# A change to a kernel

A Trainium2 kernel in raw Bass. Each change is traced through the code before it is run; then its result is given, and at the end why.

## The inputs

From the reference program:

~~~python
D_MODEL = 1024
BATCH = 1
SEQ = 1024
DEPTH = 2
CTX_LEN = 256
GRID_W = 64
NORM_EPS = 1e-6
MLSTM_WIDTH = 512
MLSTM_HEADS = 4
MLSTM_HEAD_DIM = MLSTM_WIDTH // MLSTM_HEADS
MLSTM_CHUNK = 64
RWKV_WIDTH = 512
RWKV_HEAD_DIM = 64
RWKV_HEADS = RWKV_WIDTH // RWKV_HEAD_DIM
RWKV_DECAY_LORA = 64
RWKV_ICLR_LORA = 64
RWKV_LN_EPS = 64e-5
HGRN_WIDTH = 512
HGRN_HEADS = 4
HGRN_CHUNK = 32
HYENA_WIDTH = 512
HYENA_BANDS = 16
HYENA_POS_DIM = 1 + 2 * HYENA_BANDS
HYENA_FILTER_HIDDEN = 64
HYENA_SIN_FREQ = 1.0
HYENA_FAST_DECAY = 0.3
HYENA_SLOW_DECAY = 1.5
HYENA_TARGET = 1e-2
HYENA_MOD_SHIFT = 0.05
EVEN_SPLITS = (MLSTM_WIDTH,) * 5 + (4 * MLSTM_HEADS,) + (RWKV_WIDTH,) * 4 + (2 * RWKV_DECAY_LORA, 2 * RWKV_ICLR_LORA)
EVEN_IN = sum(EVEN_SPLITS)
ODD_SPLITS = (HGRN_WIDTH,) * 5 + (HYENA_WIDTH,) * 4
ODD_IN = sum(ODD_SPLITS)
MIX_WIDTH_EVEN = MLSTM_WIDTH + RWKV_WIDTH
MIX_WIDTH_ODD = HGRN_WIDTH + HYENA_WIDTH
kernel_name = 'hybrid_mlstm_rwkv7_hgrn2_hyena_dit'
~~~

The reference program's inputs, by name, type and shape:

~~~text
x: float32 [1, 1024, 1024]
c: float32 [1, 1024]
ctx: float32 [1, 256, 1024]
c_ctx: float32 [1024]
l0_norm_g: float32 [1024]
l0_mod_w: float32 [1024, 3072]
l0_mod_b: float32 [3072]
l0_w_in: float32 [1024, 4880]
l0_w_out: float32 [1024, 1024]
l0_mlstm_conv_w: float32 [3, 1024]
l0_mlstm_gate_b: float32 [16]
l0_mlstm_norm_g: float32 [512]
l0_rwkv_mu: float32 [3, 512]
l0_rwkv_w0: float32 [2, 512]
l0_rwkv_w_up: float32 [2, 64, 512]
l0_rwkv_a0: float32 [2, 512]
l0_rwkv_a_up: float32 [2, 64, 512]
l0_rwkv_k_k: float32 [512]
l0_rwkv_k_a: float32 [512]
l0_rwkv_r_k: float32 [8, 64]
l0_rwkv_ln_w: float32 [512]
l0_rwkv_ln_b: float32 [512]
hgrn_lower_bounds: float32 [2, 512]
l1_norm_g: float32 [1024]
l1_mod_w: float32 [1024, 3072]
l1_mod_b: float32 [3072]
l1_w_in: float32 [1024, 4608]
l1_w_out: float32 [1024, 1024]
l1_hgrn_norm_g: float32 [512]
l1_hyena_short_w: float32 [3, 1536]
l1_hyena_short_b: float32 [1536]
l1_hyena_w1: float32 [33, 64]
l1_hyena_b1: float32 [64]
l1_hyena_w2: float32 [64, 64]
l1_hyena_b2: float32 [64]
l1_hyena_w3: float32 [64, 1024]
l1_hyena_bias: float32 [512]
final_norm_g: float32 [1024]
~~~

## The kernel

This version passes the check below. Parts that the changes do not touch are left out, as marked.

~~~python
from contextlib import ExitStack
import numpy as np
import concourse.bass as bass
from concourse import mybir
F32 = mybir.dt.float32
U32 = mybir.dt.uint32
ALU = mybir.AluOpType
ACT = mybir.ActivationFunctionType
AX = mybir.AxisListType
P = 128
D = 1024
KT = D // P
CTX, LAT = 256, 1024
TOK = CTX + LAT
TILES = TOK // P
CTX_TILES = CTX // P
W = 512
# ... lines 18 to 22 left out
BANK = 512
M_HEADS, M_CHUNK, M_PIECES = 4, 128, 4
R_HEADS, R_DIM, R_CHUNK = 8, 64, 64
# ... lines 26 to 29 left out
    at, where = 0, {}
# ... lines 31 to 60 left out
class Program:
    SEMAPHORES_KEPT_FREE = 40
    def __init__(self, nc, ctx, dram):
        self.nc, self.ctx, self.dram = nc, ctx, dram
        scratch = lambda name, shape: nc.dram_tensor(f"scratch_{name}", shape, F32).ap()
# ... lines 66 to 77 left out
        self.operands_loaded = [nc.alloc_semaphore(name=f"r_operands_loaded{i}") for i in range(R_RING)]
        self.v_loaded = nc.alloc_semaphore(name="r_v_loaded")
        self.mix_stored = [nc.alloc_semaphore(name=f"gp_mix_stored{i}") for i in range(3)]
        self.bonus_stored = nc.alloc_semaphore(name="gp_bonus_stored")
        self.queries_stored, self.keys_stored = (nc.alloc_semaphore(name=f"gp_{n}_stored") for n in ("queries", "keys"))
        self.last_operands_stored, self.last_bonus_stored = (nc.alloc_semaphore(name=f"r_last_{n}_stored") for n in ("operands", "bonus"))
# ... lines 84 to 97 left out
    def semaphore(self, name):
        self.in_use.append(self.nc.alloc_semaphore(name=f"{name}_{self.stages}"))
        self.free -= 1
        return self.in_use[-1]
    def semaphores(self, name, n):
        return [self.semaphore(f"{name}{i}") for i in range(n)]
    def const(self, name, rows=P):
        at, width = CONSTS[name]
        return self.consts[0:rows, at:at + width]
    def param(self, name, i, rows=P):
        at = PARAMS[name][0] + i
        return self.params[0:rows, at:at + 1]
def stage_norm_and_project(p, x, hT, w_dram, raw, qT, kT, values, gate_rows, convolve, first_weight, weight, room, masks, taps, mix_k):
    nc = p.nc
    SLOTS, X_SLOTS, MOD_SLOTS = 2, 5, 4
# ... lines 113 to 165 left out
    with ExitStack() as local:
        sb = lambda name, shape: local.enter_context(nc.sbuf_tensor(name, shape, F32))
        xt, junk, rows = room["x"], room["junk"], room["rows"]
# ... lines 169 to 176 left out
        with nc.Block() as block:
            @block.sync
            def _(sp):
# ... lines 180 to 183 left out
                def load_mod(k):
                    if k >= MOD_SLOTS:
                        sp.wait_ge(mod_products, k - MOD_SLOTS + 1)
                    sp.dma_start(mod_weight[:, k % MOD_SLOTS, :], mod_w[:, k, 0:2 * D]).then_inc(mod_loaded[k % MOD_SLOTS], 16)
                load_x(0)
                sp.dma_start(p.params[:, :], p.dram["params"]).then_inc(params_loaded, 16)
                load_mod(0)
                sp.dma_start(p.consts[:, :], p.dram["consts"]).then_inc(consts_loaded, 16)
# ... lines 192 to 207 left out
                sp.dma_start(weight[:, 0, :, 0:R_DIM + GATE_ROWS],
                             p.dram["gates"].rearrange("(k p) n -> p k n", p=P)).then_inc(weight_loaded[0], 16)
# ... lines 210 to 213 left out
            def _(pe):
# ... lines 215 to 236 left out
                def operands(name, j, g, k):
# ... lines 238 to 344 left out
            def _(dve):
# ... lines 346 to 350 left out
                def norm(i):
                    dve.wait_ge(squares_ready, i + 1)
                    nc.vector.tensor_scalar(stat[:, i, 1:2], stat[:, i, 0:1], 1.0 / D, EPS, ALU.mult, ALU.add).then_inc(mean_ready, 1)
# ... lines 354 to 373 left out
                nc.vector.tensor_copy(rows, p.psum[:, MOD, :]).then_inc(rows_ready, 1)
# ... lines 375 to 407 left out
            def _(pool):
                pool.wait_ge(turned, TILES)
                nc.gpsimd.memset(room["ones"], 1.0).then_inc(ones_set, 1)
                for g in range(GATE_GROUPS):
                    nc.gpsimd.dma_start(gate_bias[group_rows(g), :],
                                        p.dram["mod_b0"][:, 2 * D + g * BANK:2 * D + (g + 1) * BANK]).then_inc(gate_bias_loaded, 16)
                for k in range(KT):
                    if k >= GATE_SLOTS:
                        pool.wait_ge(gate_products, k - GATE_SLOTS + 1)
                    nc.gpsimd.dma_start(gate_weight[:, k % GATE_SLOTS, :], mod_w[:, k, 2 * D:3 * D]).then_inc(gate_weight_loaded[k % GATE_SLOTS], 16)
                nc.gpsimd.dma_start(masks, p.dram["const_mlstm"]).then_inc(masks_loaded, 16)
# ... lines 419 to 424 left out
    before, here, after = taps
# ... lines 426 to 450 left out
def stage_turn_back(p, y, tiles, scale, shift, factor, mix, first, offset=0, turn=turned_tile):
# ... lines 452 to 456 left out
    stored = p.semaphore("back_stored")
    with ExitStack() as local:
        mixT = local.enter_context(nc.sbuf_tensor(f"back_mixT{first}_{len(tiles)}", [P, WT, TOK], F32))
        with nc.Block() as block:
# ... lines 461 to 482 left out
            def _(sp):
# ... lines 484 to 487 left out
                sp.dma_start(mix[first:first + WT, :, at:TOK].rearrange("k p t -> p k t"), mixT[:, :, at:TOK]).then_inc(stored, 16)
                sp.wait_ge(stored, 16)
R_CHUNKS = TOK // R_CHUNK
R_PAIRS = R_HEADS // 2
R_LEVELS = 6
R_RING = 8
R_EARLY, R_EARLY_TOKENS = 2, 3 * R_CHUNK
M_IN = 5 * W + 4 * M_HEADS
R_MASKS = (4 + 1 + R_LEVELS + 1) * R_CHUNK
def const_rwkv():
    C = R_CHUNK
    s, t = np.arange(C)[:, None], np.arange(C)[None]
    out = []
    for d in range(2):
        before = (s < t) if d == 0 else (s > t)
# ... lines 503 to 508 left out
        rows = np.tile(np.concatenate(cols, axis=1), (2, 1))
# ... lines 510 to 521 left out
def stage_mlstm(p, hT, w_in, qT, kT, v_aug, work, query_log, masks, cols, carry_wide, y, sums, taps, down, spill, weight, fill_room):
    nc = p.nc
    H, C, R = M_HEADS, M_CHUNK, GATE_ROWS
# ... lines 525 to 536 left out
    steps = [(d, c) for pair in zip(scan_order(0, TILES, CTX_TILES), scan_order(1, TILES, CTX_TILES))
             for d, c in enumerate(pair)]
    N = len(steps)
# ... lines 540 to 549 left out
    CONVERTED, GATED = 3 * WT, 4 * WT
# ... lines 551 to 558 left out
    with ExitStack() as local:
# ... lines 560 to 579 left out
        with nc.Block() as block:
            @block.sync
            def _(sp):
# ... lines 583 to 587 left out
                def load_spread(i):
# ... lines 589 to 591 left out
                    rows = stored_logs[32 * d:32 * d + H, c * C:(c + 1) * C]
                    sp.dma_start(spread(i), rows.unsqueeze(0).broadcast_to([P, H, C])).then_inc(spread_loaded[i % 2], 16)
# ... lines 594 to 611 left out
            def _(pe):
# ... lines 613 to 643 left out
                def turn_keys(i):
# ... lines 645 to 651 left out
                    last.then_inc(sig["keys_turned"], 1)
# ... lines 653 to 702 left out
            def _(act):
                copied = [0]
                def copy_fill(f):
# ... lines 706 to 713 left out
                    dst = raw[:, q % 2, at:at + width] if q < GATED else down[:, q - GATED, at:at + width]
# ... lines 715 to 728 left out
                def scale_keys(i):
                    d, c = steps[i]
                    act.wait_ge(sig["keys_turned"], i + 1)
# ... lines 732 to 784 left out
            def _(pool):
                for q in range(GATED):
                    if q < CONVERTED:
                        pool.wait_ge(sig["converted"], q + 1)
                        nc.gpsimd.dma_start(spill[1 + q // WT, q % WT], shifted[:, :]).then_inc(sig["stored"], 16)
# ... lines 790 to 792 left out
                pool.wait_ge(sig["stored"], 16 * CONVERTED)
# ... lines 794 to 796 left out
            def _(dve):
# ... lines 798 to 806 left out
                def shift(q):
                    side, here = taps[:, 0, q:q + 1], taps[:, 1, q:q + 1]
                    dve.wait_ge(sig["fill_copied"], len(GROUPS) * (q + 1))
                    if q:
                        dve.wait_ge(sig["stored"], 16 * q)
# ... lines 812 to 923 left out
def mlstm_branch(p, x, free, hT, y, sums, taps, mix_k, down, spill, gate_dram, first_weight, shared):
# ... lines 925 to 927 left out
    w_in = p.dram["l0_w_in"]
    with ExitStack() as local:
# ... lines 930 to 941 left out
        room = {"x": v_aug.rearrange("p c h n -> p (c h n)")[:, 0:5 * D].rearrange("p (s n) -> p s n", n=D), "junk": down[:, 0, 0:D],
                "rows": cols.rearrange("p n c r -> p (n c r)")[:, 0:BANK],
                "gate_weight": work[:, 2 * TOK:2 * TOK + 3 * D].rearrange("p (s n) -> p s n", s=3), "gate_bias": query_log[:, 0:BANK],
                "gate_out": query_log[:, BANK:2 * BANK], "gate_dram": gate_dram, "fill_weight": fill_weight, "ones": v_aug[:, :, :, P:P + 1]}
        stage_norm_and_project(p, x, hT, w_in, raw, qT, kT, v_aug[:, :, :, 0:P], (gate_i, gate_f), convolve, first_weight, project_weight,
                               room, masks[:, :], taps, mix_k)
        stage_mlstm(p, hT, w_in, qT, kT, v_aug, work, query_log, masks, cols, carry_wide, y, sums, taps, down, spill, fill_weight, shared[:, 0:KT * W])
def load_values(sp, vT, v_dram, first, end, v_loaded):
    for q, at in ((0, R_CHUNK), (1, 0)):
        rows = slice(R_DIM * q, R_DIM * q + R_DIM)
# ... lines 952 to 964 stand in the diff
    return rate, queries, keys
def stage_gate_and_prepare(p, hT, free, w_in, y, sums, mix, spill, bonus_dram, operands, down, up, mix_k, chunk_decay, weight, arena, vT,
                           scan_masks):
    nc = p.nc
    ITEMS, SLOTS, UNITS = 2 * R_PAIRS, 5, 2 * TILES
    END = ITEMS * SLOTS
    LAST = END + 6
    PROJECT, TURN, RING, SMALL = 0, 2, 3, 7
    RINGS = 4
    p.begin_stage()
# ... lines 975 to 982 left out
    queries_stored, keys_stored = p.queries_stored, p.keys_stored
# ... lines 984 to 986 left out
    def enter(kind, n):
        for g in range(len(GROUPS)):
            reader = "rates" if kind in ("w", "a") else "spread"
            read_by[reader] += 1
            ring.append((kind, n, g, reader, read_by[reader]))
    enter("w", 0)
    for n in range(ITEMS):
        j, d = divmod(n, 2)
# ... lines 995 to 999 left out
        if n + 1 < ITEMS:
            enter("w", n + 1)
    enter("bonus", R_PAIRS - 1)
    place = {entry[:3]: r for r, entry in enumerate(ring)}
    ring_bank = lambda kind, n, g: p.psum[:, RING + place[kind, n, g] % RINGS, 0:GROUPS[g][1]]
    with ExitStack() as local:
# ... lines 1006 to 1009 left out
        rate, queries, keys = prepared(free)
# ... lines 1011 to 1014 left out
        v = lambda j: product[:, :] if j + 1 < R_PAIRS else kr[:, (j + 1) % 2, :]
# ... lines 1016 to 1019 left out
        with nc.Block() as block:
            @block.sync
            def _(sp):
                w_view = w_in.rearrange("(k p) n -> p k n", p=P)
                for i, name in enumerate(("w_up", "a_up")):
                    sp.dma_start(up[:, i, :], p.dram[name]).then_inc(sig["up_loaded"], 16)
                sp.dma_start(kr[:, 0, :], spill[2, 0]).then_inc(kr_loaded[0], 16)
                for i in range(4):
                    ks = slice(2 * i, 2 * i + 2)
                    sp.dma_start(weight[:, 0, ks, :], w_view[:, ks, 3 * W:4 * W]).then_inc(o_loaded[i], 16)
                sp.dma_start(r_in[:, :], spill[1, 0]).then_inc(sig["r_loaded"], 16)
                sp.dma_start(spread[:, :], p.dram["const_spread"]).then_inc(sig["spread_loaded"], 16)
                sp.dma_start(weight[:, 1, :, :], w_view[:, :, 4 * W:5 * W]).then_inc(sig["z_loaded"], 16)
                for j in range(R_PAIRS):
                    if j + 1 < R_PAIRS:
# ... lines 1035 to 1037 left out
                    if j + 1 < R_PAIRS:
# ... lines 1039 to 1041 left out
                    sp.dma_start(v(j), spill[3, j]).then_inc(sig["v_loaded" if j + 1 < R_PAIRS else "last_v_loaded"], 16)
                    if j + 1 < R_PAIRS:
# ... lines 1044 to 1046 left out
                sp.dma_start(scan_masks[:, 0], p.dram["const_rwkv"][:, 0:R_MASKS]).then_inc(p.masks_loaded, 16)
                sp.wait_ge(queries_stored, 48 * (ITEMS - 1))
                sp.wait_ge(keys_stored, 48 * (ITEMS - 1))
                window = scan_window(arena)
                for i, c in enumerate(scan_order(0, R_CHUNKS, CTX // R_CHUNK)[0:R_EARLY]):
                    sp.dma_start(window[:, i], operands[0, c]).then_inc(p.operands_loaded[i], 16)
                load_values(sp, vT, spill[3], 0, R_EARLY_TOKENS, p.v_loaded)
            @block.tensor
            def _(pe):
# ... lines 1056 to 1120 left out
                for s in range(LAST):
# ... lines 1122 to 1138 left out
                    t, odd = divmod(s - 4 - 2 * TILES, 2)
# ... lines 1140 to 1142 left out
            def _(act):
# ... lines 1144 to 1149 left out
                def read_rates(kind, n):
                    j, d = divmod(n, 2)
                    dst = log_w[:, :] if kind == "w" else rate[:, d, :]
# ... lines 1153 to 1156 left out
                    for g in range(len(GROUPS)):
                        act.wait_ge(sig["ring_ready"], place[kind, n, g] + 1)
                        nc.scalar.activation(group(dst, g), ring_bank(kind, n, g), ACT.Sigmoid,
                                             bias=p.param("r_w0" if kind == "w" else "r_a0", WT * d + j)).then_inc(sig["rates_read"], 1)
# ... lines 1161 to 1195 left out
                for s in range(LAST):
# ... lines 1197 to 1199 left out
                    u, odd = divmod(s - 2, 2)
# ... lines 1201 to 1216 left out
                    t, odd = divmod(s - 5 - 2 * TILES, 2)
# ... lines 1218 to 1220 left out
            def _(pool):
                for s in range(LAST):
                    n, i = divmod(s, SLOTS)
                    j, d = divmod(n, 2)
                    if i == 0 and d == 0 and 1 <= j < R_PAIRS:
                        pool.wait_ge(sig["spread_read"], ring[place["bonus", j - 1, 2]][4])
                        nc.gpsimd.dma_start(bonus_dram[j - 1], rate[:, 1, :]).then_inc(bonus_stored, 16)
# ... lines 1228 to 1233 left out
                    t, odd = divmod(s - 5 - 2 * TILES, 2)
# ... lines 1235 to 1238 left out
            def _(dve):
# ... lines 1240 to 1259 left out
                def sum_logs(n):
                    order = slice(None) if n % 2 == 0 else slice(None, None, -1)
                    dve.wait_ge(sig["rates_read"], ring[place["w", n, 2]][4])
                    then(nc.vector.tensor_tensor_scan(decay[:, order], carry_on[:, :], log_w[:, order], 0.0, ALU.mult, ALU.add))
                def multiply_bonus(j):
                    if j + 1 < R_PAIRS:
# ... lines 1266 to 1268 left out
                    for g in range(len(GROUPS)):
                        dve.wait_ge(sig["ring_ready"], place["bonus", j, g] + 1)
                        nc.vector.tensor_tensor(group(rate[:, 1, :], g), ring_bank("bonus", j, g), group(v(j), g), ALU.mult).then_inc(sig["spread_read"], 1)
# ... lines 1272 to 1287 left out
                for s in range(LAST):
                    n, i = divmod(s, SLOTS)
                    j, d = divmod(n, 2)
                    item = n < ITEMS
# ... lines 1292 to 1296 left out
                    if i == 0 and d == 0 and 1 <= j <= R_PAIRS:
                        multiply_bonus(j - 1)
                    if item and i == 1:
# ... lines 1300 to 1302 left out
                        then(nc.vector.tensor_tensor(product[:, :], kk[:, j % 2, :], rate[:, d, :], ALU.mult))
                        then(nc.vector.tensor_scalar(rate[:, d, :], rate[:, d, :], p.param("r_k_a", j), mix_k[:, j:j + 1], ALU.mult, ALU.add))
                    if item and i == 2:
# ... lines 1306 to 1308 left out
                        nc.vector.tensor_tensor(rate[:, d, :], rate[:, d, :], kr[:, j % 2, :], ALU.mult).then_inc(sig["keys_used"], 1)
                        dve.wait_ge(sig["exps_ready"], 3 * n + 3)
                        if n:
                            dve.wait_ge(queries_stored, 48 * n)
# ... lines 1313 to 1315 left out
                    if item and i == 3:
                        if n:
                            dve.wait_ge(keys_stored, 48 * n)
                        dve.wait_ge(sig["keys_used"], n + 1)
                        nc.vector.tensor_tensor(keys[:, :, 1, :], chunked(rate[:, d, :]), chunked(decay[:, :]), ALU.mult)
# ... lines 1321 to 1323 left out
                        if d == 1:
                            then(nc.vector.tensor_tensor(rate[:, 0, :], rate[:, 0, :], rate[:, 1, :], ALU.add))
                            nc.vector.scalar_tensor_tensor(rate[:, 0, :], rate[:, 0, :], p.param("r_r_k", j), r_in[:, :],
                                                           ALU.mult, ALU.mult).then_inc(sig["products_ready"], 1)
                    u, odd = divmod(s - 3, 2)
                    if odd == 0 and 0 <= u < UNITS - 1:
                        gate(u)
                    if item and i == 4 and d == 1 and j + 1 < R_PAIRS:
                        invert_norms(j + 1)
def stage_rwkv_scan(p, arena, operands, v_dram, vT, own, chunk_decay, y, next_weights, free, bonus_dram):
    nc = p.nc
    C, J = R_CHUNK, R_PAIRS
    HALF = J * C
    TOP = R_LEVELS - 1
    steps = [(d, c) for d in range(2) for c in scan_order(d, R_CHUNKS, CTX // R_CHUNK)]
    N = len(steps)
    TURN_ROUND = N // 2
# ... lines 1341 to 1347 stand in the diff
    turned_masks_loaded = p.semaphore("r_turned_masks_loaded")
    operands_loaded, v_loaded, masks_loaded = p.operands_loaded, p.v_loaded, p.masks_loaded
    pads_cleared = p.semaphore("r_pads_cleared")
    products_ready = p.semaphore("r_products_ready")
    strict_ready = p.semaphore("r_strict_ready")
    products_read = p.semaphore("r_products_read")
    strict_read = p.semaphore("r_strict_read")
    level0_ready = p.semaphore("r_level0_ready")
    half_ready = p.semaphore("r_half_ready")
    half_copied = p.semaphore("r_half_copied")
    upper_ready = p.semaphore("r_upper_ready")
    upper_merged = p.semaphore("r_upper_merged")
    lower_turned = p.semaphore("r_lower_turned")
    keys_turned = p.semaphore("r_keys_turned")
    v_turned = p.semaphore("r_v_turned")
# ... lines 1363 to 1372 left out
    outputs_ready = p.semaphore("r_outputs_ready")
# ... lines 1374 to 1376 left out
    part = lambda q: slice(C * q, C * q + C)
    both = [(j, q) for j in range(J) for q in range(2)]
    with ExitStack() as local:
        sb = lambda name, shape: local.enter_context(nc.sbuf_tensor(f"r_{name}", shape, F32))
        window = scan_window(arena)
        queries, keys = (lambda s: window[:, s % SLOTS, 0]), (lambda s: window[:, s % SLOTS, 1])
        prod = sb("prod", [P, 2, 2, 2, J, 2 * C])
        strict_t = sb("strict_t", [P, 2, 2, J, C])
        inv = sb("inv", [P, 2, 2, 2, J // 2, C])
        lower = sb("lower", [P, 2, J, C])
        half = sb("half", [P, 2, J, C])
        rest, pulled = sb("rest", [P, J, C]), sb("pulled", [P, 2, J, C])
        k_tok = sb("k_tok", [P, 2, J, P])
        uv = sb("uv", [P, 2, 2, 2, J, C])
        state = sb("state", [P, J, C])
        y_turned = sb("y_turned", [P, 2, J, C])
        product_mask = lambda d, q: own[:, d, 2 * C * q:2 * C * (q + 1)].unsqueeze(1).broadcast_to([P, J, 2 * C])
        column = lambda d, n: own[:, d, n * C:(n + 1) * C].unsqueeze(1)
        added_to_pairs = lambda d, n: column(d, 5 + n).unsqueeze(1).bitcast(U32).broadcast_to([P, 2, J, C])
        identity = column(0, 5 + R_LEVELS).unsqueeze(1).broadcast_to([P, 2, J // 2, C])
        PAIR, KEYS, TURN, STRICT, CHAIN, OUT = 0, (2, 5), 3, 5, 6, 7
        bank = lambda b: p.psum[:, b, :]
        narrow = lambda a: a.rearrange("p (j n) -> p j n", n=C)
        paired = lambda a: a.rearrange("p (j n) -> p j n", n=P)
        at = lambda lane, j: slice((lane * J + j) * C, (lane * J + j + 1) * C)
        flat = lambda a: a.rearrange("p l j n -> p (l j) n")
        fours = [(lane, jj) for lane in range(2) for jj in range(J // 2)]
        quarters = [(0, 0), (1, 1), (0, 1), (1, 0)]
        four = lambda lane, jj: lane * (J // 2) + jj
        own_inverse = lambda b, lane, j, q: inv[part(q), b % 2, (j % 2) ^ q, lane, j // 2, :]
        pair_bank = lambda which, lane, jj: bank(PAIR + which)[:, four(lane, jj) * C:(four(lane, jj) + 1) * C]
        pair_banks = p.psum[:, PAIR:PAIR + 2, 0:HALF]
        with nc.Block() as block:
# ... lines 1410 to 1446 stand in the diff
                        pe.wait_ge(keys_copied, 2 * (b - 1))
                    for j, q in both:
                        last = nc.tensor.matmul(bank(STRICT)[part(q), at(lane, j)], queries(s)[part(q), j, q, :],
                                                keys(s)[part(q), j, q, :], start=True, stop=True)
                    last.then_inc(strict_ready, 1)
                def products(b, lane):
                    s = 2 * b + lane
                    if s:
                        pe.wait_ge(products_read, 2 * s)
                    if b:
# ... lines 1457 to 1461 left out
                def turn_keys(b):
                    for lane in range(2):
# ... lines 1464 to 1466 left out
                        if lane == 1:
                            pe.wait_ge(strict_read, min(2 * (b + 2), N))
                        for j in range(J):
                            last = nc.tensor.transpose(bank(KEYS[lane])[:, j * P:(j + 1) * P],
                                                       keys(s)[:, j].rearrange("p k t -> p (k t)"), p.const("ident"))
                        last.then_inc(keys_turned, 1)
                def turn_v(b, lane):
                    s, c = 2 * b + lane, steps[2 * b + lane][1]
                    if s == 0:
                        pe.wait_ge(v_loaded, 32)
# ... lines 1477 to 1482 stand in the diff
                    for j in range(J):
                        last = nc.tensor.transpose(bank(TURN + 1)[:, j * P:(j + 1) * P], vT[:, j, c * C:c * C + 2 * C], p.const("ident"))
                    last.then_inc(v_turned, 1)
                def pull(b):
                    pe.wait_ge(v_copied, 2 * (b + 1))
                    pe.wait_ge(state_ready, 2 * b + 1)
                    for lane in range(2):
                        for j, q in both:
                            last = nc.tensor.matmul(bank(CHAIN)[part(q), at(lane, j)], prod[part(1 - q), b % 2, lane, q, j, part(q)],
                                                    uv[part(1 - q), b % 2, lane, q, j, :], start=True, stop=True)
# ... lines 1493 to 1501 left out
                def solve_chunk(b, lane):
                    s = 2 * b + lane
                    pe.wait_ge(rest_copied, s + 1)
                    pe.wait_ge(upper_merged, TOP * (b + 1))
# ... lines 1506 to 1524 left out
                def end_outputs(b, lane):
                    for j, q in both:
                        last = nc.tensor.matmul(bank(OUT)[part(1 - q), at(0, j)], prod[:, b % 2, lane, q, j, part(1 - q)],
                                                uv[:, b % 2, lane, q, j, :], start=False, stop=(j == J - 1))
                    last.then_inc(outputs_ready, 1)
                def half_product(b, n):
# ... lines 1531 to 1533 left out
                    if b or n > 1:
                        pe.wait_ge(upper_merged, TOP * b + n - 1)
# ... lines 1536 to 1539 left out
                    last.then_inc(half_ready, 1)
                def upper_product(b, n):
                    pe.wait_ge(lower_turned, TOP * b + n)
                    pe.wait_ge(half_copied, TOP * b + n)
# ... lines 1544 to 1547 left out
                    last.then_inc(upper_ready, 1)
# ... lines 1549 to 1552 left out
                for b in range(B):
                    before, ahead = b > 0, b + 1 < B
# ... lines 1555 to 1557 left out
                    if ahead:
# ... lines 1559 to 1600 left out
            def _(act):
                def copy_half(b, n):
                    act.wait_ge(half_ready, TOP * b + n)
                    if b or n > 1:
                        act.wait_ge(upper_ready, TOP * b + n - 1)
                    nc.scalar.copy(half[:, :, :, :].rearrange("p q f n -> p q (f n)"), pair_banks).then_inc(half_copied, 1)
                def copy_keys(b, lane):
                    act.wait_ge(keys_turned, 2 * b + lane + 1)
                    nc.scalar.copy(k_tok[:, lane], paired(bank(KEYS[lane]))).then_inc(keys_copied, 1)
                def copy_v(b, lane):
                    act.wait_ge(v_turned, 2 * b + lane + 1)
# ... lines 1612 to 1624 left out
                def copy_strict(b, lane):
                    s = 2 * b + lane
                    act.wait_ge(strict_ready, s + 1)
                    if b >= 2:
                        act.wait_ge(half_ready, TOP * (b - 1))
                    nc.scalar.copy(strict_t[:, b % 2, lane], narrow(bank(STRICT)[:, lane * HALF:(lane + 1) * HALF])).then_inc(strict_read, 1)
                def copy_y(b, lane):
                    s = 2 * b + lane
                    act.wait_ge(outputs_ready, s + 1)
# ... lines 1634 to 1640 left out
                for b in range(B):
                    before, ahead = b > 0, b + 1 < B
# ... lines 1643 to 1671 left out
            def _(pool):
# ... lines 1673 to 1693 left out
                nc.gpsimd.memset(vT[part(0), :, 0:C], 0.0).then_inc(pads_cleared, 1)
                pool.wait_ge(pads_cleared, 1)
                nc.gpsimd.memset(vT[part(1), :, TOK:], 0.0).then_inc(pads_cleared, 1)
# ... lines 1697 to 1701 left out
                for b in range(B):
                    before, ahead = b > 0, b + 1 < B
# ... lines 1704 to 1718 left out
            def _(dve):
# ... lines 1720 to 1724 left out
                def read_products(b, lane, q):
                    s = 2 * b + lane
                    dve.wait_ge(products_ready, s + 1)
                    if b >= 2:
                        dve.wait_ge(outputs_ready, s - 3)
                    nc.vector.tensor_tensor(prod[:, b % 2, lane, q], paired(bank(TURN + q)), product_mask(direction(b), q), ALU.mult).then_inc(products_read, 1)
                def turn_inverse(b, n):
                    if n == 1:
                        dve.wait_ge(level0_ready, 4 * (b + 1))
                    if b or n > 1:
                        dve.wait_ge(upper_merged, TOP * b + n - 1)
# ... lines 1736 to 1740 left out
                def merge_upper(b, n):
                    dve.wait_ge(upper_ready, TOP * b + n)
# ... lines 1743 to 1751 left out
                def update_state(b, lane):
# ... lines 1753 to 1758 left out
                    nc.vector.tensor_tensor(
                        state[:, :, :], state[:, :, :], chunk_decay[:, d, :, c].unsqueeze(2).broadcast_to([P, J, C]), ALU.mult).then_inc(state_ready, 1)
# ... lines 1761 to 1766 left out
                for b in range(B):
                    before, ahead = b > 0, b + 1 < B
                    if b == 1:
                        dve.wait_ge(turned_masks_loaded, 16)
# ... lines 1771 to 1799 left out
def stage_finish(p, y_chunks, bonus_dram, factor_dram, mix, weights, late, gate_dram, x, x_out, stored, next_gate_dram, hT, weight):
    nc = p.nc
    H, SLOTS = R_HEADS, 3
# ... lines 1803 to 1823 left out
    with ExitStack() as local:
# ... lines 1825 to 1830 left out
        bias, rows = sb("bias", [P, 2, BANK]), sb("rows", [P, BANK])
# ... lines 1832 to 1847 left out
        with nc.Block() as block:
            @block.sync
            def _(sp):
                def load_bonus(t):
                    sp.dma_start(bonus[:, t % SLOTS], bonus_dram[:, :, tokens(t)]).then_inc(bonus_loaded[t % SLOTS], 16)
# ... lines 1853 to 1858 left out
                def load_weight(k):
                    sp.dma_start(weight[:, k, :], p.dram["l0_w_out"][k * P:(k + 1) * P, :]).then_inc(rows_loaded[k], 16)
                load_bonus(0)
                for g in range(SHIFT_SCALE + GATE_GROUPS):
                    sp.dma_start(bias[group_rows(g % SHIFT_SCALE), g // SHIFT_SCALE, :],
                                 p.dram["mod_b1"][:, g * BANK:(g + 1) * BANK]).then_inc(sig["bias_loaded"], 16)
# ... lines 1865 to 1980 left out
            def _(act):
# ... lines 1982 to 1995 left out
                def copy_low(t):
# ... lines 1997 to 2000 left out
                    for k in range(WT):
                        dst, form = on_grid(k, t)
# ... lines 2003 to 2025 left out
            def _(pool):
# ... lines 2027 to 2031 left out
                def load_gate_weight(k):
                    if k >= GATE_SLOTS:
                        pool.wait_ge(sig["gate_products"], k - GATE_SLOTS + 1)
                    nc.gpsimd.dma_start(gate_weight[:, k % GATE_SLOTS, :], mod_w[:, k, 2 * D:3 * D]).then_inc(gate_weight_loaded[k % GATE_SLOTS], 16)
                def store(t):
                    pool.wait_ge(sig["summed"], t + 1)
                    nc.gpsimd.dma_start(x_out(t), res[:, t % 2, :]).then_inc(stored[t % 2], 16)
# ... lines 2039 to 2049 left out
                for g in range(GATE_GROUPS):
                    pool.wait_ge(sig["gate_rows"], g + 1)
                    nc.gpsimd.dma_start(next_gate_dram[:, g * BANK:(g + 1) * BANK], rows[group_rows(g), :]).then_inc(sig["gate_stored"], 16)
                for s in range(2):
                    pool.wait_ge(stored[s], 16 * (TILES // 2))
                pool.wait_ge(sig["gate_stored"], 16 * GATE_GROUPS)
            @block.vector
            def _(dve):
# ... lines 2058 to 2080 left out
                def finish_rows(t):
                    out = res[:, t % 2, :]
                    dve.wait_ge(sig["products_ready"], t + 1)
                    if t >= 2:
                        dve.wait_ge(stored[t % 2], 16 * (t // 2))
# ... lines 2086 to 2091 left out
                    nc.vector.tensor_scalar(stat[:, t, 1:2], stat[:, t, 0:1], 1.0 / D, EPS, ALU.mult, ALU.add).then_inc(sig["means_ready"], 1)
# ... lines 2093 to 2097 left out
                def copy_high(t):
                    dve.wait_ge(sig["high_turned"], t + 1)
                    r = region(t)
                    for k in range(WT):
                        dst, form = on_grid(WT + k, t)
# ... lines 2103 to 2132 left out
def first_layer(p, arena, hT, mix, spill, gate, x0, x1):
# ... lines 2134 to 2137 left out
    with ExitStack() as outer:
# ... lines 2139 to 2142 left out
        operands, bonus_dram = p.scratch["operands"], p.scratch["bonus"]
        shared = so("shared", [P, 2 * KT * W])
        vT = shared[:, 0:WT * (R_CHUNK + TOK)].rearrange("p (j t) -> p j t", j=WT)
# ... lines 2146 to 2157 left out
        next_weights = lambda k: arena[:, ring + 2 * D * k:ring + 2 * D * (k + 1)] if k < KT - 2 else spare[:, k - KT + 2]
# ... lines 2159 to 2168 left out
def stage_output(p, layer, weight, arena, mix, gate_dram, x, tiles, x_out, stored, final_gain=None):
# ... lines 2170 to 2182 left out
    at = tiles[0] * P
    with ExitStack() as local:
# ... lines 2185 to 2193 left out
        with nc.Block() as block:
            @block.sync
            def _(sp):
# ... lines 2197 to 2201 left out
                for i, t in enumerate(tiles):
# ... lines 2203 to 2205 left out
                    if i:
                        sp.wait_ge(finished, i)
                        sp.dma_start(x_out(tiles[i - 1]), res[:, (i - 1) % 2, :]).then_inc(stored[(i - 1) % 2], 16)
                sp.wait_ge(finished, len(tiles))
                sp.dma_start(x_out(tiles[-1]), res[:, 1, :]).then_inc(stored[1], 16)
                sp.wait_ge(stored[0], 16 * len(tiles) // 2)
                sp.wait_ge(stored[1], 16 * len(tiles) // 2)
# ... lines 2213 to 2243 left out
            def _(dve):
# ... lines 2245 to 2250 left out
                for i, t in enumerate(tiles):
                    dve.wait_ge(products_ready, i + 1)
                    dve.wait_ge(x_loaded[i % 2], 16 * (i // 2 + 1))
                    if i >= 2:
                        dve.wait_ge(stored[i % 2], 16 * (i // 2))
# ... lines 2256 to 2261 left out
                    if final_gain is not None:
                        dve.wait_ge(squares_ready, i + 1)
                        nc.vector.tensor_scalar(stat[:, i, 1:2], stat[:, i, 0:1], 1.0 / D, EPS, ALU.mult, ALU.add).then_inc(roots_ready, 1)
# ... lines 2265 to 2275 left out
        before = (s < t) if d == 0 else (s > t)
# ... lines 2277 to 2280 left out
def stage_hgrn(p, arena, hT, w_dram, mix, shared):
    nc = p.nc
    H, C, L = G_HEADS, G_CHUNK, G_LEVELS
    SLOTS, RING, BANKS, PIECES = TILES, 3, 3, G_PIECES
# ... lines 2285 to 2306 left out
        before = total
# ... lines 2308 to 2336 left out
    at = RING * LAT
# ... lines 2338 to 2351 left out
    with ExitStack() as local:
# ... lines 2353 to 2369 left out
        with nc.Block() as block:
            @block.sync
            def _(sp):
                w_view = w_dram.rearrange("(k p) n -> p k n", p=P)
                sp.dma_start(free[:, 0:(2 * L + 1) * P], p.dram["const_hgrn"]).then_inc(masks_loaded, 16)
# ... lines 2375 to 2382 left out
                for row in (0, 1, 2, 3, 5, 6, 7):
                    sp.dma_start(out_weight[:, row, :], p.dram["l1_w_out"][row * P:(row + 1) * P, :]).then_inc(p.out_rows_loaded[row], 16)
                sp.wait_ge(sig["fill_ready"], last_of["z", H - 1])
                sp.dma_start(out_weight[:, 4, :], p.dram["l1_w_out"][4 * P:5 * P, :]).then_inc(p.out_rows_loaded[4], 16)
                for row in OUT_AHEAD:
                    if row < H:
                        sp.wait_ge(sig["stored"], 32 * (row + 1))
                    sp.dma_start(mixT_next[:, row, CTX:TOK], mix[row, :, CTX:TOK]).then_inc(p.out_rows_loaded[row], 16)
            @block.gpsimd
            def _(pool):
                for head in range(H):
                    pool.wait_ge(sig["silu_ready"], head + 1)
                    for part in range(2):
# ... lines 2396 to 2399 left out
                        nc.gpsimd.dma_start(mix[head, :, CTX + part * BANK:CTX + (part + 1) * BANK], mixT[:, columns]).then_inc(sig["stored"], 16)
                pool.wait_ge(sig["stored"], 32 * H)
            @block.tensor
            def _(pe):
# ... lines 2404 to 2462 left out
                for s in range(LAST):
# ... lines 2464 to 2475 left out
                    if scan and i < SLOTS - 1:
                        if s > SLOTS:
                            pe.wait_ge(sig["keys_copied"], (SLOTS - 1) * u + i)
                        nc.tensor.transpose(keys_bank, k_decayed(u)[:, c * C:(c + 1) * C], p.const("ident")).then_inc(sig["keys_turned"], 1)
# ... lines 2480 to 2504 left out
            def _(act):
                def copy_fill(f):
# ... lines 2507 to 2525 left out
                    elif name == "v":
                        tiles = part[1] - part[0]
                        dst = v[:, head % 2, part[0]:part[1], :].rearrange("p t n -> p (t n)")
                        nc.scalar.copy(dst, src[:, 0:tiles * P]).then_inc(sig["fill_copied"], 1)
                    else:
                        first, width = part[:2]
                        if name in ("q", "z"):
                            dst = (q if name == "q" else z)[:, head % 2, first - CTX:first - CTX + width]
                        else:
                            dst = gates[:, head % 2, int(name[-1]), first:first + width]
# ... lines 2536 to 2755 left out
def const_hyena():
# ... lines 2757 to 2764 left out
    window = (np.exp(-t[:, None] * deltas) + f32(0.05)).astype(f32)
# ... lines 2766 to 2775 left out
def conv_product(p, raw, uT, out, which):
    nc = p.nc
    dst = (uT, out, out)[which]
    def finish(then, j):
        n = which * WT + j
        before, here, after = (p.param("short_w", 3 * WT * tap + n) for tap in range(3))
# ... lines 2782 to 2790 left out
def stage_hyena_inputs(p, hT, w_in, raw, uT, x0T, x1T, token_sums, hidden, w3, sums, differences, magnitudes, spare):
# ... lines 2792 to 2798 left out
    PAIRS, UNITS, PRODUCTS, EVICTIONS, BANKS, FILTER = 2 * WT, 4, 7, 7, 6, 6
# ... lines 2800 to 2835 left out
    with ExitStack() as local:
# ... lines 2837 to 2839 left out
        window, size = (spare[:, 2 * W * i:2 * W * (i + 1)].rearrange("p (n w) -> p n w", n=2) for i in range(2))
# ... lines 2841 to 3094 left out
def stage_transforms(p, u_tok, sums, differences, magnitudes, uT, x0T, z, matrix, coefficients, work, spectra, mix, shared, spare):
# ... lines 3096 to 3112 left out
    stored = p.semaphore("t_stored")
# ... lines 3114 to 3283 left out
def grid_columns(a):
    columns_per_tile = P // GRID_H
    def rows(t):
# ... lines 3287 to 3289 left out
def build_program(nc, dram, out):
    with ExitStack() as ctx:
# ... lines 3292 to 3297 left out
        with ExitStack() as second:
            shared = second.enter_context(nc.sbuf_tensor("second_shared", [P, G_PIECES * KT * P + 4 * TOK], F32))
# ... lines 3300 to 3303 left out
def host_arrays(inputs):
# ... lines 3305 to 3308 left out
    def rows(v, n=P):
# ... lines 3310 to 3316 left out
    for kind in range(2):
# ... lines 3318 to 3350 left out
def kernel(**inputs):
# ... lines 3352 to 3354 left out
    arrays, dram = {}, {}
    for name, a in host_arrays(inputs).items():
        arrays[f"in_{name}"] = a
        dram[name] = nc.dram_tensor(f"in_{name}", a.shape, mybir.dt.from_np(a.dtype), kind="ExternalInput").ap()
# ... lines 3359 to 3362 left out
~~~

## The check

Each version is built for the chip and then run in the instruction-level simulator with its race detector on. The run must end, and the outputs must be finite and agree with the reference within bounds. A version can fail by a data race, a semaphore race, a deadlock, NaN or inf, wrong values, a read of memory that it has not written, or a refusal by the build. The simulator fills memory that was never written with NaN and refuses most reads of bytes that still belong to an earlier tile.

## Change 1, to the kernel above

~~~diff
--- before.py
+++ after.py
@@ -952,13 +952,13 @@
         sp.dma_start(vT[rows, :, at + first:at + end], v_dram[:, rows, first:end].rearrange("k p t -> p k t")).then_inc(v_loaded, 16)
 def scan_window(arena):
     return arena[:, 0:R_RING * 4 * R_PAIRS * R_CHUNK].rearrange("p (s o j k t) -> p s o j k t", s=R_RING, o=2, j=R_PAIRS, k=2)
-def store_operands(engine, operands, kind, n, tile, stored):
+def store_operands(engine, operands, kind, n, tile, stored, chunks=slice(0, R_CHUNKS)):
     j, d = divmod(n, 2)
     dst = operands[d, :, :, kind, j].rearrange("c p k t -> p c k t")
     even, odd = slice(0, R_DIM), slice(R_DIM, P)
-    engine.dma_start(dst[even], tile[even]).then_inc(stored, 16)
+    engine.dma_start(dst[even, chunks], tile[even, chunks]).then_inc(stored, 16)
     for k in range(2):
-        engine.dma_start(dst[odd, :, 1 - k], tile[odd, :, k]).then_inc(stored, 16)
+        engine.dma_start(dst[odd, chunks, 1 - k], tile[odd, chunks, k]).then_inc(stored, 16)
 def prepared(free):
     rate = free[:, 0:2 * TOK].rearrange("p (k t) -> p k t", k=2)
     queries, keys = (free[:, 2 * n * TOK:2 * (n + 1) * TOK].rearrange("p (c k t) -> p c k t", k=2, t=R_CHUNK) for n in (2, 3))
@@ -1341,7 +1341,10 @@
     direction = lambda b: steps[2 * b][0]
     B = N // 2
     SLOTS = R_RING
-    ITEMS, STORES_AT = 2 * R_PAIRS, R_EARLY + 3
+    ITEMS = 2 * R_PAIRS
+    PARTS, STORE_PARTS, NEXT_PARTS, V_FIRST = 4, 4, 8, 9 * C
+    BEFORE_NEXT = 2 * J + 2 * STORE_PARTS + PARTS
+    landed = lambda s: 16 * ((1 if s % SLOTS < R_EARLY else PARTS) + PARTS * (s // SLOTS))
     p.begin_stage()
     next_loaded = p.semaphore("r_next_loaded")
     v_rest_loaded = p.semaphore("r_v_rest_loaded")
@@ -1410,37 +1413,85 @@
             @block.sync
             def _(sp):
                 rate, last_queries, last_keys = prepared(free)
-                for s, (d, c) in enumerate(steps):
-                    if s >= SLOTS:
-                        sp.wait_ge(outputs_ready, s - SLOTS + 1)
-                    if s == TURN_ROUND:
+                next_view = p.dram["l1_mod_w"].rearrange("(p k) n -> p k n", k=KT)
+                given = [0]
+                def load_part(s, e):
+                    d, c = steps[s]
+                    rows = slice(e * P // PARTS, (e + 1) * P // PARTS)
+                    sp.dma_start(window[rows, s % SLOTS], operands[d, c, rows]).then_inc(operands_loaded[s % SLOTS], 16)
+                def load_value_part(n):
+                    j, q = divmod(n, 2)
+                    rows, at = slice(C * q, C * q + C), C * (1 - q)
+                    sp.dma_start(vT[rows, j, at + V_FIRST:at + TOK], v_dram[j, rows, V_FIRST:TOK]).then_inc(v_rest_loaded, 16)
+                def store_part(n):
+                    kind, e = divmod(n, STORE_PARTS)
+                    chunks = slice(e * R_CHUNKS // STORE_PARTS, (e + 1) * R_CHUNKS // STORE_PARTS)
+                    store_operands(nc.sync, operands, kind, ITEMS - 1, last_keys if kind else last_queries,
+                                   p.last_operands_stored, chunks)
+                def store_bonus_part(e):
+                    rows = slice(e * P // PARTS, (e + 1) * P // PARTS)
+                    sp.dma_start(bonus_dram[R_PAIRS - 1, rows], rate[rows, 1, :]).then_inc(p.last_bonus_stored, 16)
+                def load_next_part(n):
+                    if n == 0:
                         sp.wait_ge(p.queries_stored, 48 * (ITEMS - 1))
                         sp.wait_ge(p.keys_stored, 48 * (ITEMS - 1))
-                        sp.wait_ge(p.last_operands_stored, 96)
-                    if s >= R_EARLY:
-                        sp.dma_start(window[:, s % SLOTS], operands[d, c]).then_inc(operands_loaded[s % SLOTS], 16)
-                    if s == R_EARLY + 1:
-                        load_values(sp, vT, v_dram, R_EARLY_TOKENS, TOK, v_rest_loaded)
-                        sp.dma_start(own[:, 1], p.dram["const_rwkv"][:, R_MASKS:2 * R_MASKS]).then_inc(turned_masks_loaded, 16)
-                    if s == STORES_AT:
-                        store_operands(nc.sync, operands, 0, ITEMS - 1, last_queries, p.last_operands_stored)
-                        store_operands(nc.sync, operands, 1, ITEMS - 1, last_keys, p.last_operands_stored)
-                        sp.dma_start(bonus_dram[R_PAIRS - 1], rate[:, 1, :]).then_inc(p.last_bonus_stored, 16)
-                    k = s - TURN_ROUND
-                    if k == 0:
+                        sp.wait_ge(p.last_operands_stored, 96 * STORE_PARTS)
                         sp.wait_ge(p.bonus_stored, 16 * (R_PAIRS - 1))
-                        sp.wait_ge(p.last_bonus_stored, 16)
-                    if 0 <= k < KT:
-                        sp.dma_start(next_weights(k), p.dram["l1_mod_w"].rearrange("(p k) n -> p k n", k=KT)[:, k, 0:2 * D]
-                                     ).then_inc(next_loaded, 16)
-                sp.wait_ge(next_loaded, 16 * KT)
+                        sp.wait_ge(p.last_bonus_stored, 16 * PARTS)
+                    k, e = divmod(n, NEXT_PARTS)
+                    rows = slice(e * P // NEXT_PARTS, (e + 1) * P // NEXT_PARTS)
+                    sp.dma_start(next_weights(k)[rows], next_view[rows, k, 0:2 * D]).then_inc(next_loaded, 16)
+                def behind():
+                    n = given[0]
+                    given[0] += 1
+                    if n < 2 * J:
+                        load_value_part(n)
+                    elif n < 2 * J + 2 * STORE_PARTS:
+                        store_part(n - 2 * J)
+                    elif n < BEFORE_NEXT:
+                        store_bonus_part(n - 2 * J - 2 * STORE_PARTS)
+                    elif n < BEFORE_NEXT + KT * NEXT_PARTS:
+                        load_next_part(n - BEFORE_NEXT)
+                for s in range(R_EARLY, 4):
+                    for e in range(PARTS):
+                        load_part(s, e)
+                load_values(sp, vT, v_dram, R_EARLY_TOKENS, V_FIRST, v_rest_loaded)
+                sp.dma_start(own[:, 1], p.dram["const_rwkv"][:, R_MASKS:2 * R_MASKS]).then_inc(turned_masks_loaded, 16)
+                for b in range(B):
+                    ahead = b + 2 < B
+                    if ahead and 2 * b + 4 >= SLOTS:
+                        sp.wait_ge(outputs_ready, 2 * b + 4 - SLOTS + 2)
+                    if 2 * b + 4 == TURN_ROUND:
+                        sp.wait_ge(p.queries_stored, 48 * (ITEMS - 1))
+                        sp.wait_ge(p.keys_stored, 48 * (ITEMS - 1))
+                        sp.wait_ge(p.last_operands_stored, 96 * STORE_PARTS)
+                    for n in range(1, TOP + 1):
+                        sp.wait_ge(half_ready, TOP * b + n)
+                        if ahead and n <= PARTS:
+                            load_part(2 * b + 4 + (n - 1) // 2, 2 * ((n - 1) % 2))
+                        if n > PARTS:
+                            behind()
+                        if n == 2 and b:
+                            sp.wait_ge(outputs_ready, 2 * b - 1)
+                            behind()
+                        if n == 4:
+                            sp.wait_ge(v_turned, 2 * b + 2)
+                            behind()
+                        sp.wait_ge(upper_ready, TOP * b + n)
+                        if ahead and n <= PARTS:
+                            load_part(2 * b + 4 + (n - 1) // 2, 2 * ((n - 1) % 2) + 1)
+                        if n > PARTS:
+                            behind()
+                    sp.wait_ge(keys_turned, 2 * b + 1)
+                    behind()
+                sp.wait_ge(next_loaded, 16 * KT * NEXT_PARTS)
                 for i in range(3):
                     sp.wait_ge(p.mix_stored[i], 16 * len(range(i, TILES, 3)))
             @block.tensor
             def _(pe):
                 def strict_products(b, lane):
                     s = 2 * b + lane
-                    pe.wait_ge(operands_loaded[s % SLOTS], 16 * (s // SLOTS + 1))
+                    pe.wait_ge(operands_loaded[s % SLOTS], landed(s))
                     if s:
                         pe.wait_ge(strict_read, s)
                     if lane == 0 and b >= 2:
@@ -1477,6 +1528,8 @@
                         pe.wait_ge(pads_cleared, 2)
                     if s == R_EARLY:
                         pe.wait_ge(v_rest_loaded, 32)
+                    if C * (c + 2) > V_FIRST and s < TURN_ROUND:
+                        pe.wait_ge(v_rest_loaded, 32 + 32 * J)
                     pe.wait_ge(products_read, min(4 * (b + 1) + 2 * lane, 2 * N))
                     if s:
                         pe.wait_ge(v_copied, s)
~~~

### Trace

1. The diff, in order.
- `store_operands` gains `chunks`, which slices the DRAM destination and the SBUF tile; still three DMAs of +16 per call.
- Constants: `PARTS=4`, `STORE_PARTS=4`, `NEXT_PARTS=8`, `V_FIRST=576`, `BEFORE_NEXT=20`, `landed(s)`.
- The sync block: operand loads in four row parts on `operands_loaded`; values split at token 576 on `v_rest_loaded`; last stores, bonus and next weights issued in parts by `behind()`, paced by `half_ready`, `upper_ready`, `v_turned`, `keys_turned`, `outputs_ready`.
- Tensor queue: `strict_products` waits `landed(s)`.
- Tensor queue: `turn_v` gets a wait for `32 + 32 * J` on `v_rest_loaded`.

2. Sizes: TOK 1280, C 64, R_CHUNKS 20, N 40, B 20, TURN_ROUND 20, TOP 5, J 4, SLOTS 8, R_EARLY 2, R_EARLY_TOKENS 192, ITEMS 8. No buffer or semaphore is added, so space needs no sum.

3. Do the operand counts match? Slots 0 and 1 take one early DMA in the previous stage (+16), then four parts (+64) per round. `landed(0)=16`, `landed(8)=16*(1+4)=80`. Slot 2: `landed(2)=64`, `landed(10)=128`. The last, s=39, is slot 7, round 4: 16*(4+16)=320, five rounds of 64. Each wait asks for everything issued on that slot up to its step. The next round's parts follow `outputs_ready`, which the tensor queue raises after consuming the slot. The counts agree.

4. Are slots overwritten while still read? Trip b loads steps 2b+4 and 2b+5, which replace 2b-4 and 2b-3. The wait is `outputs_ready >= 2*b + 4 - SLOTS + 2` = 2b-2, meaning steps 0 to 2b-3 are out. At b=2 it asks 2, and slots 0 and 1 are reused. At b=17, the last with `ahead`, it asks 32 and loads 38 and 39 over 30 and 31. All four parts per step are issued: n=1 gives parts 0 and 1 of the first step, n=2 parts 2 and 3, n=3 and n=4 the second. Closed by that wait.

5. Can the pacing deadlock? Steps 2 and 3 are loaded before the loop, 4 and 5 in trip 0, and so on, two pairs ahead of the solve. `strict_read` in `turn_keys(b)` asks for pair b+1, whose loads belong to trip b-1. The progress counters' totals for trip b need no load of trip b. `outputs_ready >= 2b-1` asks for lane 0 of the previous pair. The full tensor schedule is left out, but no printed line makes a cycle.

6. Are all the background pieces issued? Trip 0 calls `behind()` four times (n=4, twice at n=5, once at the end); later trips five. The total is 4+19*5=99, against 20+64=84 pieces. Value parts are 0 to 7, stores 8 to 15, bonus 16 to 19. Before trip 8, 4+35=39 calls have happened, so the wait for `96 * STORE_PARTS`=384 at `2 * b + 4 == TURN_ROUND` has its 8*3 DMAs of 16 issued. The wait for next weights is 16*8*8=1024, matching 64 pieces.

7. Do the next weights overwrite sources of pending stores? Piece 20 falls in trip 4, earlier than before. `load_next_part(0)` first waits for `queries_stored`, `keys_stored`, 384 on `last_operands_stored`, `bonus_stored` and 64 on `last_bonus_stored`; the stores and bonus reads are thus complete. The operand stores are split as 5 chunks each, 20 in all. The exact placement of `spare` is left out.

8. Do late value parts cover their readers? For q=0 they write vT columns 640 to 1344, for q=1 columns 576 to 1280. A read by `turn_v` spans columns 64c to 64c+128. At c=7 it ends at 576; at c=8 it ends at 640, reaching q=1's new columns. The condition `C * (c + 2) > V_FIRST` is 576 > 576, false, at c=7, and 640 > 576 at c=8. There it asks 160: 32 from the two DMAs of `load_values`, 128 from eight parts. Data coverage is right for these.

9. What of the unchanged wait, `if s == R_EARLY: pe.wait_ge(v_rest_loaded, 32)`? It used to ask for all that was issued on the semaphore, two DMAs. Now `v_rest_loaded` also counts `load_value_part`. The question is whether part 0 can be in flight before step 2's wait passes.

10. Part 0 is issued in trip 0 at n=4, after `half_ready >= 4` and `v_turned >= 2`. The latter says steps 0 and 1 were turned. Those use tokens below 192 and, of the value loads, wait only on `v_loaded`. Neither implies that `load_values(..., R_EARLY_TOKENS, V_FIRST, v_rest_loaded)` has landed, and the sync queue never waits on `v_rest_loaded`. The wait for 32 stands at step 2, after `turn_v(0,1)` in the in-order tensor stream.

11. Could `half_ready >= 4` be raised only after step 2's wait? The tensor loop is left out. Printed lines show `turn_v(0,1)` needs `products_read` 6 and `turn_v(1,0)` needs 8, so pair 1's last products come between. The sync block places its check of `v_turned` for pair b at level 4, which suggests the step 2 turn comes later. The ordering that would save the wait is not printed anywhere.

12. The values: `load_values` q=0 adds 16, q=1 adds 16, part 0 adds 16. 32 can be reached by mixed engine completions of q=0, q=1 and part 0 while q=1 is still moving. The Trainium skill's DMA page says DMAs in flight that share a semaphore can satisfy a wait before an earlier one landed, and completion is not FIFO per issuing engine. Parts 1 to 3 follow in the same trip and add more. So the wait can be met by different increments, and step 2's transpose of columns 128 to 256 may read rows 64 to 127 before they land.

13. Other shared counters: `last_operands_stored`, `last_bonus_stored` and `next_loaded` are waited for only at their full totals. `turned_masks_loaded` has one DMA. Row slices of 32 and 16 partitions are plain DMA operands with equal shapes on both sides.

14. The ring counts, slot reuse and totals hold; the weak place is the intermediate wait for 32 on `v_rest_loaded`, with a third DMA able to count toward it. The forecast is a semaphore race there, with the unprinted place of step 2's turn as the remaining doubt.

Verdict before the run: it fails with a semaphore race (chance of passing: 27 in 100).

### Result

The version failed with a semaphore race.

~~~text
SemaphoreRace: PE (I-5640) waits for semaphore $142 r_v_rest_loaded_4 >= 32, which can be met by SP (I-4810) (incremented it to 16), SP (I-4811) (incremented it to 32) and also by SP (I-4832) (incremented it to 64), SP (I-4834) (incremented it to 80): on hardware the wait may pass after either.
~~~

## Trying a fix

Steps 9 to 12 found it: the wait for 32 at s == R_EARLY counts I-4810 and I-4811 of load_values, while I-4832 and I-4834, likely load_value_part pieces, reach 64 and 80. The sync queue must see 32 before piece 0; that needs no further semaphore.

~~~diff
--- before.py
+++ after.py
@@ -1421,4 +1421,6 @@
                     sp.dma_start(window[rows, s % SLOTS], operands[d, c, rows]).then_inc(operands_loaded[s % SLOTS], 16)
                 def load_value_part(n):
+                    if n == 0:
+                        sp.wait_ge(v_rest_loaded, 32)
                     j, q = divmod(n, 2)
                     rows, at = slice(C * q, C * q + C), C * (1 - q)
~~~

All eight pieces now follow both increments that the tensor queue counts, so its wait for 32 is safe; the total of 160 is unchanged. The new wait needs only two DMAs already issued, so it adds no cycle. The other split counters are waited for at full totals or per slot. Doubt remains over a second fault that the first hid: the earlier next weights in the arena, or the sync pacing against unprinted tensor order. Chance of passing: 80 in 100.

The patched version passed the check.

The run confirms that holding the first value part until `v_rest_loaded` reaches 32 removes the race and that no second fault shows; the patched version was not run on a chip. It cures the fault. It gives up the overlap of the value parts with the two DMAs of `load_values`, and the wait also holds back the operand parts queued behind it. A semaphore of the parts' own would be another place to mend.

## Why change 1 failed

The rule for a wait that counts DMAs still in flight is that an increment which the wait did not count is safe only when it is ordered after that wait or after the increments that the wait counted. Before the change, 32 was the full total of `v_rest_loaded`, so nothing else could count. The DMA page of the Trainium skill adds that completion is not FIFO per issuing engine, so a chip could transpose `vT` before tokens 192 to 576, which the two DMAs of `load_values` bring, have all arrived; not run.

The trace in hindsight. The forecast was right. Steps 9, 10 and 12 decided it, and they hold. Step 11 left a doubt about the unprinted tensor loop; the result settles it, since the message names later increments that can meet the wait. Step 12 put part 0 first, while the message lists the increments to 64 and 80, which by the count are parts 1 and 2; the step also foresaw parts 1 to 3. Step 5 left the deadlock question open and step 7 the placement of `spare`; the patched version, with the same stores and the same pacing plus one wait, settles both for the check.

To carry over. When a change adds DMAs to a semaphore that already has a wait below its new total, check every older wait on it: the new increments should be ordered after that wait or after the increments it counts, or the wait raised to the full new total, or the new DMAs given their own semaphore.
